# A change to a kernel

A Trainium2 kernel in Tile for eight cores. Each change is traced through the code before it is run; then its result is given, and at the end why.

## The inputs

From the reference program:

~~~python
D_MODEL = 1024
BATCH = 1
SEQ = 512
DEPTH = 2
D_MIX = D_MODEL
D_A = D_MIX // 2
N_HEADS_A = 8
HEAD_DIM_A = D_A // N_HEADS_A
CHUNK = 128
D_B = D_MIX - D_A
N_GROUPS_B = 8
HYENA_ORDER = 2
N_PROJ_B = HYENA_ORDER + 1
SHORT_K = 3
IN_COLS = 2 * D_A + N_PROJ_B * D_B
FILTER_EMB = 33
FILTER_BANDS = (FILTER_EMB - 1) // 2
FILTER_WIDTH = 64
FILTER_OUT_SCALE = 0.1
DECAY_TARGET = 1e-2
FAST_DECAY_PCT = 0.3
SLOW_DECAY_PCT = 1.5
MAX_DECAY = math.log(DECAY_TARGET) / FAST_DECAY_PCT
MIN_DECAY = math.log(DECAY_TARGET) / SLOW_DECAY_PCT
D_FF = 2816
HALF_STEP = 0.5
RMS_EPS = 1e-6
LN_EPS = 1e-5
kernel_name = 'hybrid_gmlp_hyena_macaron_encoder'
_drawn_inputs = setup_float32
def setup_float32(seed: int = 0) -> dict:
    key = jax.random.key(0)
    ks = iter(jax.random.split(key, 40))
    def nrm(shape, scale):
        return jax.random.normal(next(ks), shape, jnp.float32) * scale
    def gain(shape):
        return 1.0 + nrm(shape, 0.05)
    L = DEPTH
    return {
        'x': nrm((BATCH, SEQ, D_MODEL), 1.0),
        'ffn1_pre_g': gain((L, D_MODEL)),
        'ffn1_w_gate': nrm((L, D_MODEL, D_FF), D_MODEL ** -0.5),
        'ffn1_w_up': nrm((L, D_MODEL, D_FF), D_MODEL ** -0.5),
        'ffn1_w_down': nrm((L, D_FF, D_MODEL), D_FF ** -0.5),
        'ffn1_post_g': gain((L, D_MODEL)),
        'mix_pre_g': gain((L, D_MODEL)),
        'mix_w_in': nrm((L, D_MODEL, IN_COLS), D_MODEL ** -0.5),
        'gmlp_ln_g': gain((L, D_A)),
        'gmlp_ln_b': nrm((L, D_A), 0.02),
        'gmlp_w_s': nrm((L, N_HEADS_A, CHUNK, CHUNK), CHUNK ** -0.5),
        'gmlp_b_s': gain((L, N_HEADS_A, CHUNK)),
        'hy_conv_w': nrm((L, SHORT_K, N_PROJ_B * D_B), SHORT_K ** -0.5),
        'hy_conv_b': nrm((L, N_PROJ_B * D_B), 0.02),
        'hy_filt_w1': nrm((L, FILTER_EMB, FILTER_WIDTH), FILTER_EMB ** -0.5),
        'hy_filt_b1': nrm((L, FILTER_WIDTH), 0.1),
        'hy_filt_w2': nrm((L, FILTER_WIDTH, FILTER_WIDTH), FILTER_WIDTH ** -0.5),
        'hy_filt_b2': nrm((L, FILTER_WIDTH), 0.1),
        'hy_filt_w3': nrm((L, FILTER_WIDTH, FILTER_WIDTH), FILTER_WIDTH ** -0.5),
        'hy_filt_b3': nrm((L, FILTER_WIDTH), 0.1),
        'hy_filt_freq': gain((L, FILTER_WIDTH)),
        'hy_filt_w_out': nrm((L, FILTER_WIDTH, HYENA_ORDER * 2 * D_B), FILTER_OUT_SCALE * FILTER_WIDTH ** -0.5),
        'hy_skip': nrm((L, HYENA_ORDER, D_B), 0.5),
        'mix_w_out': nrm((L, D_MIX, D_MODEL), D_MIX ** -0.5),
        'mix_post_g': gain((L, D_MODEL)),
        'ffn2_pre_g': gain((L, D_MODEL)),
        'ffn2_w_gate': nrm((L, D_MODEL, D_FF), D_MODEL ** -0.5),
        'ffn2_w_up': nrm((L, D_MODEL, D_FF), D_MODEL ** -0.5),
        'ffn2_w_down': nrm((L, D_FF, D_MODEL), D_FF ** -0.5),
        'ffn2_post_g': gain((L, D_MODEL)),
    }
def setup_float32(seed=0):
    import zlib
    import numpy as np
    out = dict(_drawn_inputs(seed))
    spreads = {}
    factors = {'gmlp_ln_b': 4.33}
    for name, (base, spread) in spreads.items():
        noise = np.random.default_rng([zlib.crc32(name.encode()), seed]).standard_normal(out[name].shape)
        drawn = base * np.exp(spread * noise) if base else spread * noise
        out[name] = __import__('jax').numpy.asarray(drawn.astype(out[name].dtype))
    for name, factor in factors.items():
        out[name] = (out[name] * factor).astype(out[name].dtype)
    return out
def setup_inputs():
    return {k: jnp.asarray(v).astype(jnp.bfloat16) for k, v in setup_float32(0).items()}
~~~

## The kernel

This version passes the check below. Parts that the changes do not touch are left out, as marked.

~~~python
import math
import ml_dtypes
import numpy as np
import concourse.bass as bass
from concourse import mybir
BF = mybir.dt.bfloat16
F32 = mybir.dt.float32
ALU = mybir.AluOpType
ACTF = mybir.ActivationFunctionType
AX = mybir.AxisListType
GROUPS = [list(range(8))]
ALL8 = ("core_a", "core_b", "hbm")
L = 2
KM = [128, 128, 96]
TWO_PI = 2.0 * math.pi
MAGIC = 1.5 * 2.0**23
def input_shard_spec():
    col = (None, None, ALL8)
    return {
        "ffn1_w_gate": col, "ffn1_w_up": col, "ffn1_w_down": (None, ALL8, None),
        "ffn2_w_gate": col, "ffn2_w_up": col, "ffn2_w_down": (None, ALL8, None),
        "gmlp_ln_g": (None, ALL8), "gmlp_ln_b": (None, ALL8),
        "gmlp_w_s": (None, ALL8, None, None), "gmlp_b_s": (None, ALL8, None),
        "hy_skip": (None, None, ALL8),
    }
# ... lines 26 to 41 left out
        [np.eye(128).astype(bf).view(np.uint16), blk.astype(np.float32).view(np.uint16)], axis=1)
    mk = nc.inline_tensor
    return {
        "zT": mk(np.ascontiguousarray(z.T).astype(bf), name="c_zT"),
        "dec": mk(dec, name="c_dec"),
        "F": mk(fmat.astype(bf), name="c_F"),
        "FT": mk(np.ascontiguousarray(fmat.T).astype(bf), name="c_FT"),
        "c1": mk(c1.view(bf), name="c_c1"),
    }
def kq(j):
    return (j % 4) * 2 + j // 4
def weave(gen, points, hooks=None, finish=True):
    hooks = {} if hooks is None else hooks
    for i, p in enumerate(points):
        f = (lambda: next(gen, None)) if i + 1 < len(points) or not finish else (lambda: run(gen))
        hooks.setdefault(p, []).append(f)
    return hooks
def run(gen):
    for _ in gen:
        pass
class K:
    def __init__(self, tc, ins, outs):
        self.tc, self.nc, self.ins, self.out = tc, tc.nc, ins, outs[0]
        self.gates = {}
    def dep(self, later, earlier):
        self.tc.add_manual_dep(
            later.ins, earlier.ins.name,
            mybir.DependencyInfo(mybir.DependencyClass.Sync, mybir.DependencyReason.DATA),
            reason="pace",
        )
    def mm_tile(self, shape, dt=F32):
        return self.ps.tile(shape, dt, tag="mm", bufs=4, name="mmps")
    def warm(self, n, tag="wm"):
        ps = self.ps.tile([128, 512], F32, tag=tag, bufs=4 if tag == "mm" else 1, name="wm")
        for _ in range(n):
            self.nc.tensor.matmul(ps[:], lhsT=self.zeros[:, 0:128], rhs=self.zeros[:], start=True, stop=True)
    def load(self, dst, src, after=None):
        d = self.nc.sync.dma_start(out=dst, in_=src)
        if after is not None:
            self.dep(d, after)
        return d
    def table(self, func):
        t = self.sm.tile([128, 1], F32, tag="tab", bufs=1, name="tab")
        self.nc.scalar.activation(out=t[:], in_=self.mhalf, func=func)
    def ffn_weights(self, pre, l):
        p = self.wp
        wg = p.tile([128, 8, 352], BF, name=f"{pre}g{l}")
        wu = p.tile([128, 8, 352], BF, name=f"{pre}u{l}")
        wd = p.tile([128, 3, 1024], BF, name=f"{pre}d{l}")
        return wg, wu, wd
    def load_gu(self, pre, l, w, after=None, half=None, pieces=None):
        pieces = range(4) if half is None and pieces is None else pieces if half is None else (2 * half, 2 * half + 1)
        for i in pieces:
            k = i // 2 * 4
            dst, nm = ((w[0], "_w_gate"), (w[1], "_w_up"))[i % 2]
            src = self.ins[pre + nm][l].rearrange("(k p) n -> p k n", p=128)
            self.load(dst[:, k:k + 4, :], src[:, k:k + 4], after)
    def load_dn(self, pre, l, w, after=None):
        src = self.ins[pre + "_w_down"][l]
        self.load(w[2][:, 0:2, :], src[0:256, :].rearrange("(k p) n -> p k n", p=128), after)
        self.load(w[2][0:96, 2, :], src[256:352, :], after)
    def load_win(self, l, after=None):
        src = self.ins["mix_w_in"][l].rearrange("(k p) (b c) -> b p k c", p=128, c=512)
        for i, b in enumerate((2, 3, 0, 4, 1)):
            self.load(self.win[l][:, :, i], src[b][:, :, bass.ds(self.pid * 64, 64)], after)
    def load_wout(self, l, after=None):
        src = self.ins["mix_w_out"][l]
        self.load(self.wout[l][0:64, :], src[bass.ds(self.pid * 64, 64), :], after)
        self.load(self.wout[l][64:128, :], src[bass.ds(self.pid * 64 + 512, 64), :], after)
    def rsqrt(self, v, tag):
        r = self.sm.tile([128, 1], F32, tag=tag, bufs=2, name=tag)
        self.nc.gpsimd.tensor_tensor(out=r[:], in0=v, in1=self.mhalf, op=ALU.pow)
        return r
    def scaled(self, x, r2):
        h = self.sm.tile([128, 256], BF, tag="h", bufs=2, name="h")
        self.nc.vector.tensor_scalar(out=h[:], in0=x[:], scalar1=r2[:], scalar2=None, op0=ALU.mult)
        return h
    def send_h(self, half, h, pre_idx):
        nc, tc = self.nc, self.tc
        tp = [self.ps.tile([128, 128], BF, tag="bt", bufs=2, name="tp") for _ in range(2)]
        for u in range(2):
            nc.tensor.transpose(tp[u][:], h[:, u * 128:(u + 1) * 128], self.ident)
        hT = [self.sm.tile([128, 32, 4], BF, tag=f"hT{u}", bufs=2, name="hT") for u in range(2)]
        ev = self.ev[half]
        with tc.collective(replica_groups=GROUPS, shared_outs=[e[:] for e in ev], sems=2, stream=f"ag{half}") as cc:
            for u in range(2):
                g = self.cv[:, pre_idx * 8:(pre_idx + 1) * 8].rearrange("d (q u) -> d u q", u=2)[:, u, :]
                ev_done = nc.vector.tensor_tensor(
                    out=hT[u][:].rearrange("d x q -> d q x"), in0=tp[u][:].rearrange("d (q x) -> d q x", q=4),
                    in1=g.unsqueeze(2).broadcast_to([128, 4, 32]), op=ALU.mult,
                )
                n = cc.remote_dma_broadcast_einops(
                    ev[u][:], hT[u][:].rearrange("d x q -> d (x q)"), remote_sem=cc.sems[u], repeat="R p f -> S p R f")
            for u in range(2):
                cc.wait_inc(cc.sems[u], n, acquire=[ev[u][:]])
        return ev_done
    def norm_local(self, half):
        nc = self.nc
        xt, h0 = self.xt[half], self.h0[half]
        p = self.sm.tile([128, 2, 2], F32, tag="np", bufs=2, name="np")
        dg = []
        for t in range(2):
            for c in range(2):
                xs = xt[:, t, c * 512:(c + 1) * 512]
                acc = p[:, t, c:c + 1]
                if c == 1:
                    junk = self.sm.tile([128, 512], F32, tag="fa", bufs=1, name="fa")
                    nc.vector.scalar_tensor_tensor(out=junk[:], in0=xs, scalar=1.0 / 1024, in1=xs, op0=ALU.mult,
                                                   op1=ALU.mult, accum_out=acc)
                else:
                    junk = self.sm.tile([128, 512], BF, tag="junkN", bufs=2, name="junkN")
                    nc.scalar.activation(out=junk[:], in_=xs, func=ACTF.Square, scale=1.0 / 32, accum_out=acc)
        yield
        for t in range(2):
            v = self.sm.tile([128, 1], F32, tag="nv", bufs=2, name="nv")
            nc.vector.tensor_scalar(out=v[:], in0=p[:, t, 0:1], scalar1=p[:, t, 1:2], scalar2=1e-6,
                                    op0=ALU.add, op1=ALU.add)
            dg.append(self.rsqrt(v[:], "nr"))
        yield
        for t in range(2):
            d = self.sm.tile([128, 128], BF, tag="nd", bufs=2, name="nd")
            nc.vector.tensor_scalar(out=d[:], in0=self.ident, scalar1=dg[t][:], scalar2=None, op0=ALU.mult)
            dg[t] = d
        yield
        for t in range(2):
            ts = slice(t * 128, (t + 1) * 128)
            for g in range(2):
                ps = self.mm_tile([128, 4, 128])
                for i in range(4):
                    b = g * 4 + i
                    nc.tensor.matmul(ps[:, i, :], lhsT=xt[:, t, b * 128:(b + 1) * 128], rhs=dg[t][:], start=True, stop=True)
                if g == 0 or half == 1:
                    gs = slice(g * 4, g * 4 + 4)
                    nc.vector.tensor_tensor(out=h0[:, gs, ts], in0=ps[:],
                                            in1=self.cv[:, gs].unsqueeze(2).broadcast_to([128, 4, 128]), op=ALU.mult)
                else:
                    for i in range(4):
                        nc.scalar.activation(out=h0[:, 4 + i, ts], in_=ps[:, i, :], func=ACTF.Copy,
                                             scale=self.cv[:, 4 + i:5 + i])
            yield
    def own_norm(self):
        nc = self.nc
        st = self.sm.tile([128, 2], F32, tag="st0", bufs=1, name="st0")
        for half in range(2):
            nc.vector.tensor_copy(self.x[half][:], self.xb[half][:])
            junk = self.sm.tile([128, 256], BF, tag="junkA2", bufs=2, name="junkA2")
            nc.scalar.activation(out=junk[:], in_=self.xb[half][:], func=ACTF.Square, accum_out=st[:, half:half + 1])
        yield
        pm = self.ps.tile([128, 4], F32, tag="bt", bufs=2, name="pm")
        nc.tensor.matmul(pm[:, 0:2], lhsT=self.blk, rhs=st[:], start=True, stop=True)
        for half in range(2):
            nc.vector.tensor_scalar(out=self.msx[half][:], in0=pm[:, half:half + 1], scalar1=1e-6, scalar2=None, op0=ALU.add)
    def exchange(self, half, part):
        tc = self.tc
        rv = self.rv[half]
        with tc.collective(replica_groups=GROUPS, shared_outs=[r[:] for r in rv], sems=2, stream=f"rs{half}") as cc:
            for c in range(2):
                n = cc.remote_dma_broadcast_einops(
                    rv[c][:], part[c][:].rearrange("p q t n -> p (q t) n"), remote_sem=cc.sems[c],
                    rearrange="R (S p) f n -> S (f p) R n")
            for c in range(2):
                cc.wait_inc(cc.sems[c], n, acquire=[rv[c][:]])
    def sum_pe(self, rv, tag):
        s = self.mm_tile([128, 128]) if tag == "mm" else self.ps.tile([128, 128], F32, tag="bs", bufs=1, name="s")
        for r in range(8):
            self.summed = self.nc.tensor.matmul(s[:], lhsT=self.ident, rhs=rv[:, r, :], start=(r == 0), stop=(r == 7))
        return s
    def boundary(self, half, kind, l, pre_idx, fast=False, defer=False, late=True):
        nc = self.nc
        scale = 1.0 if kind == 1 else 0.5
        rv, x = self.rv[half], self.x[half]
        st = self.st[half]
        sx = self.sm.tile([128, 2, 2], F32, tag="sx", bufs=2, name="sx")
        sg = self.sm.tile([128, 256], F32, tag="sg", bufs=2, name="sg")
        junk = lambda t, dt: self.sm.tile([128, 128], dt, tag=t, bufs=2, name=t)
        cs = [slice(0, 128), slice(128, 256)]
        def square(c, s):
            nc.scalar.activation(out=junk("junkA", BF)[:], in_=s[:], func=ACTF.Square, accum_out=st[:, c:c + 1])
        def gained(c, s):
            nc.vector.scalar_tensor_tensor(out=sg[:, cs[c]], in0=s[:], scalar=scale, in1=self.post[kind][:, l, cs[c]],
                                           op0=ALU.mult, op1=ALU.mult)
        def cross(c):
            if pre_idx is not None:
                nc.scalar.activation(out=junk("junkA", BF)[:], in_=sg[:, cs[c]], func=ACTF.Square,
                                     accum_out=sx[:, 1, c:c + 1])
                nc.vector.scalar_tensor_tensor(out=junk("junkV", F32)[:], in0=sg[:, cs[c]], scalar=2.0, in1=x[:, cs[c]],
                                               op0=ALU.mult, op1=ALU.mult, accum_out=sx[:, 0, c:c + 1])
        if fast:
            s0 = self.sum_pe(rv[0], "mm")
            square(0, s0)
            gained(0, s0)
            yield
            s1 = self.sum_pe(rv[1], "bs")
            square(1, s1)
            gained(1, s1)
            cross(0)
            cross(1)
        else:
            s0 = self.sm.tile([128, 128], F32, tag="trs", bufs=2, name="trs")
            nc.vector.tensor_reduce(out=s0[:], in_=rv[0][:].rearrange("p r n -> p n r"), axis=AX.X, op=ALU.add)
            square(0, s0)
            gained(0, s0)
            cross(0)
            yield
            s1 = self.sum_pe(rv[1], "bs")
            square(1, s1)
            gained(1, s1)
            cross(1)
        yield
        pm = self.ps.tile([128, 4], F32, tag="bt", bufs=2, name="pm")
        nc.tensor.matmul(pm[:, 0:3], lhsT=self.blk, rhs=st[:], start=True, stop=True)
        v1 = self.sm.tile([128, 1], F32, tag="v1", bufs=2, name="v1")
        nc.vector.tensor_reduce(out=v1[:], in_=pm[:, 0:3], axis=AX.X, op=ALU.add)
        r = self.rsqrt(v1[:], "r1")
        if pre_idx is None:
            yield
            xo = self.sm.tile([128, 256], BF, tag="h", bufs=2, name="xo")
            nc.vector.scalar_tensor_tensor(out=xo[:], in0=sg[:], scalar=r[:], in1=x[:], op0=ALU.mult, op1=ALU.add)
            self.send_out(half, xo)
            return
        if not defer:
            yield
        pm2 = self.ps.tile([128, 4], F32, tag="bt", bufs=2, name="pm2")
        nc.tensor.matmul(pm2[:], lhsT=self.blk, rhs=sx[:].rearrange("p k c -> p (k c)"), start=True, stop=True)
        cx = self.sm.tile([128, 2], F32, tag="cx", bufs=2, name="cx")
        nc.vector.tensor_reduce(out=cx[:], in_=pm2[:].rearrange("p (k c) -> p k c", k=2), axis=AX.X, op=ALU.add)
        if defer:
            yield
            yield from self.send_unscaled(half, pre_idx, sg, r, cx)
            return
        t1 = self.sm.tile([128, 1], F32, tag="t1", bufs=2, name="t1")
        nc.vector.tensor_scalar(out=t1[:], in0=cx[:, 1:2], scalar1=r[:], scalar2=cx[:, 0:1], op0=ALU.mult, op1=ALU.add)
        v2 = self.sm.tile([128, 1], F32, tag="v2", bufs=2, name="v2")
        nc.vector.tensor_scalar(out=v2[:], in0=t1[:], scalar1=r[:], scalar2=self.msx[half][:], op0=ALU.mult, op1=ALU.add)
        r2 = self.rsqrt(v2[:], "r2")
        nc.vector.scalar_tensor_tensor(out=x[:], in0=sg[:], scalar=r[:], in1=x[:], op0=ALU.mult, op1=ALU.add)
        nc.gpsimd.tensor_copy(self.msx[half][:], v2[:])
        yield
        h = self.scaled(x, r2)
        if late:
            yield
        self.hT_done = self.send_h(half, h, pre_idx)
    def send_unscaled(self, half, pre_idx, sg, r, cx):
        nc, tc = self.nc, self.tc
        x = self.x[half]
        h = self.sm.tile([128, 256], BF, tag="h", bufs=2, name="h")
        for u in range(2):
            c = slice(u * 128, u * 128 + 128)
            nc.vector.scalar_tensor_tensor(out=h[:, c], in0=sg[:, c], scalar=r[:], in1=x[:, c], op0=ALU.mult, op1=ALU.add)
        self.hT_done = self.send_h(half, h, pre_idx)
        yield
        t1 = self.sm.tile([128, 1], F32, tag="t1", bufs=2, name="t1")
        nc.vector.tensor_scalar(out=t1[:], in0=cx[:, 1:2], scalar1=r[:], scalar2=cx[:, 0:1], op0=ALU.mult, op1=ALU.add)
        v2 = self.sm.tile([128, 1], F32, tag="v2", bufs=2, name="v2")
        nc.vector.tensor_scalar(out=v2[:], in0=t1[:], scalar1=r[:], scalar2=self.msx[half][:], op0=ALU.mult, op1=ALU.add)
        r2 = self.rsqrt(v2[:], "r2")
        nc.vector.scalar_tensor_tensor(out=x[:], in0=sg[:], scalar=r[:], in1=x[:], op0=ALU.mult, op1=ALU.add)
        d2 = self.sm.tile([32, 32], F32, tag="d2", bufs=2, name="d2")
        nc.gpsimd.tensor_scalar(out=d2[:], in0=self.ident[0:32, 0:32], scalar1=r2[0:32], scalar2=None, op0=ALU.mult)
        nc.gpsimd.tensor_copy(self.msx[half][:], v2[:])
        yield
        pr = self.mm_tile([128, 32])
        nc.tensor.matmul(pr[:], lhsT=self.ones32[:], rhs=d2[:], start=True, stop=True)
        mine = self.sm.tile([128, 32], F32, tag="rmine", bufs=2, name="rmine")
        nc.scalar.copy(out=mine[:], in_=pr[:])
        R = self.R
        with tc.collective(replica_groups=GROUPS, shared_outs=[R[:]], sems=1, stream=f"st{half}") as cc:
            n = cc.remote_dma_broadcast_einops(R[:], mine[:], remote_sem=cc.sems[0], repeat="R p f -> S p R f")
            cc.wait_inc(cc.sems[0], n, acquire=[R[:]])
    def send_out(self, half, xo):
        tc, nc = self.tc, self.nc
        ev = self.xt[half][:].rearrange("p t (r n) -> p (t r) n", r=4)
        with tc.collective(replica_groups=GROUPS, shared_outs=[ev], sems=1, stream=f"ag{half}") as cc:
            n = cc.remote_dma_broadcast_einops(ev, xo[:], remote_sem=cc.sems[0], repeat="R p f -> S p R f")
            cc.wait_inc(cc.sems[0], n, acquire=[ev])
    def store_out(self, half, after=None):
        nc, ev = self.nc, self.xt[half][:].rearrange("p t (r n) -> p (t r) n", r=4)
        dst = self.out[0, half * 256:(half + 1) * 256, :].rearrange("(r s) (q n) -> q s r n", r=8, q=4)
        for q in range(4):
            eng = nc.sync if q % 2 == 0 or half == 0 else nc.scalar
            d = eng.dma_start(out=dst[q], in_=ev[q * 32:q * 32 + 32])
            if after is not None:
                self.dep(d, after)
    def tok(self, half, j):
        return self.ev[half][j // 4][:].rearrange("p r (x q) -> p (r x) q", q=4)[:, :, j % 4]
    def hview(self, half, j, first):
        src = self.h0[half][:, j, :] if first else self.tok(half, j)
        return src.rearrange("p (r t x) -> p t r x", r=8, t=2)
    def ffn_half(self, w, half, kind, l, hooks, R=None):
        nc = self.nc
        wg, wu, wd = w
# ... lines 333 to 336 left out
        aT = self.sm.tile([128, 3, 256], BF, tag=f"aT{half}", bufs=1, name="aT")
        point = 0
        def at():
            nonlocal point
            self.last = mm
            for f in hooks.get(point, ()):
                f()
            point += 1
        for m in range(3):
            M = KM[m]
            for i, wt in enumerate((wg, wu)):
# ... lines 348 to 355 left out
                if i == 0:
                    sil = self.sm.tile([128, 256], BF, tag="sil", bufs=3, name="sil")
                    pre = ps
                    if R is not None:
                        pre = self.sm.tile([128, 256], F32, tag="gpre", bufs=2, name="gpre")
# ... lines 361 to 370 left out
        def down(ps, k, i, qs):
            K = KM[k]
            nc.tensor.matmul(ps, lhsT=aT[:K, k, (i % 2) * 128:(i % 2) * 128 + 128], rhs=self.cols(wd[:K, k, :], i // 2)[:, qs],
                             start=(k == 0), stop=(k == 2))
# ... lines 375 to 396 left out
    def part_tiles(self, half):
        return [self.sm.tile([128, 4, 2, 128], BF, tag=f"part{half}{c}", bufs=1, name="part") for c in range(2)]
    def cols(self, w, c):
        return w.rearrange("k (q c n) -> k c q n", q=4, c=2)[:, c]
    def put_part(self, part, ps, i, act=(0,)):
        o = part[i // 2][:, :, i % 2, :]
        src = ps[:].rearrange("p (a n) -> p a n", a=4)
        if i in act:
            self.nc.scalar.copy(out=o, in_=src)
        else:
            self.nc.vector.tensor_copy(o, src)
    def in_a(self, l, half):
        nc, w = self.nc, self.win[l]
        ps = self.mm_tile([128, 256])
        for j in range(8):
            nc.tensor.matmul(ps[:], lhsT=w[:, kq(j), 0:2, :],
                             rhs=self.tok(half, j), start=(j == 0), stop=(j == 7))
        nc.vector.tensor_copy(self.p01[:, 1 + half * 256:1 + (half + 1) * 256], ps[:])
    def in_v(self, l, half):
        nc, w = self.nc, self.win[l]
        ps = self.mm_tile([128, 2, 64])
        for t in range(2):
            for j in range(8):
                nc.tensor.matmul(ps[:, t, :], lhsT=self.tok(half, j)[:, t * 128:(t + 1) * 128],
                                 rhs=w[:, kq(j), 4, :], start=(j == 0), stop=(j == 7))
        return ps
    def gelu_v(self, half, ps):
        self.nc.scalar.activation(out=self.vg[half][:], in_=ps[:], func=ACTF.Gelu)
    def stats_v(self, half):
        nc, tc = self.nc, self.tc
        vg = self.vg[half]
        vst = self.sm.tile([128, 4], F32, tag=f"vst{half}", bufs=1, name="vst")
        nc.vector.tensor_reduce(out=vst[:, 0:2], in_=vg[:], axis=AX.X, op=ALU.add)
        sq = self.sm.tile([128, 2, 64], F32, tag="vsq", bufs=2, name="vsq")
        nc.vector.tensor_tensor(out=sq[:], in0=vg[:], in1=vg[:], op=ALU.mult)
        nc.vector.tensor_reduce(out=vst[:, 2:4], in_=sq[:], axis=AX.X, op=ALU.add)
        va = self.vall[half]
        with tc.collective(replica_groups=GROUPS, shared_outs=[va[:]], sems=1, stream=f"st{half}") as cc:
            n = cc.remote_dma_broadcast_einops(va[:], vst[:], remote_sem=cc.sems[0], repeat="R p f -> S p R f")
            cc.wait_inc(cc.sems[0], n, acquire=[va[:]])
    def in_b(self, l, half):
        nc, w = self.nc, self.win[l]
        ps = self.mm_tile([128, 256])
        for j in range(8):
            mm = nc.tensor.matmul(ps[:], lhsT=w[:, kq(j), 2:4, :],
                                  rhs=self.tok(half, j), start=(j == 0), stop=(j == 7))
        nc.scalar.copy(out=self.p2[64:128, 1 + half * 256:1 + (half + 1) * 256], in_=ps[64:128, :])
        nc.scalar.activation(out=self.ug[:, half * 256:(half + 1) * 256], in_=ps[0:64, :], func=ACTF.Gelu)
        self.gates[("in", l, half)] = mm
    def conv01(self, l, lo, hi):
        nc = self.nc
        ps = self.mm_tile([128, hi - lo, 128])
        for n in range(lo, hi):
            for k in range(3):
                nc.tensor.matmul(ps[:, n - lo, :], lhsT=self.p01[:, n * 128 + k:n * 128 + k + 128],
                                 rhs=self.dg[:, l * 3 + k, :], start=(k == 0), stop=(k == 2))
        for c in (slice(0, 64), slice(64, 128)):
            nc.vector.tensor_tensor(out=self.zc[:, lo:hi, c], in0=ps[:, :, c],
                                    in1=self.cb[:, l:l + 1, c].broadcast_to([128, hi - lo, 64]), op=ALU.add)
    def conv2(self, l, half):
        nc = self.nc
        hs = slice(64, 128)
        lo, hi = (0, 255) if half == 0 else (255, 512)
        ps = self.mm_tile([128, 512])
        for k in range(3):
            nc.tensor.matmul(ps[:, 0:hi - lo], lhsT=self.dg[hs, 6 + l * 3 + k, :], rhs=self.p2[hs, lo + k:hi + k],
                             start=(k == 0), stop=(k == 2))
        nc.scalar.activation(out=self.p2c[hs, lo:hi], in_=ps[hs, 0:hi - lo], func=ACTF.Identity,
                             bias=self.cv[hs, 60 + l:61 + l])
    def gmlp_norm(self, half):
        nc = self.nc
        tl = lambda n, w: self.sm.tile([128, w], F32, tag=n, bufs=2, name=n)
# ... lines 469 to 481 left out
        vn = self.sm.tile([128, 2, 64], BF, tag="vn", bufs=2, name="vn")
# ... lines 483 to 486 left out
    def gmlp_mix(self, l, half, vn):
        nc = self.nc
        ps = self.mm_tile([128, 2, 128])
        for t in range(2):
            nc.tensor.matmul(ps[0:64, t, :], lhsT=vn[:, t, :], rhs=self.wsT[:, l, :], start=True, stop=True)
        return ps
    def gmlp_gate(self, l, half, ps):
        nc = self.nc
        tg = self.sm.tile([64, 2, 128], F32, tag="tg", bufs=2, name="tg")
        nc.vector.scalar_tensor_tensor(
            out=tg[:], in0=ps[0:64], scalar=self.cv[0:64, 60 + l:61 + l],
            in1=self.E[:, l, :].unsqueeze(1).broadcast_to([64, 2, 128]), op0=ALU.mult, op1=ALU.add)
        nc.vector.tensor_tensor(out=self.ym_view(half, slice(0, 64)),
                                in0=tg[:].rearrange("p n (r t x) -> p (n r) t x", t=2, x=16),
                                in1=self.ug[:, half * 256:(half + 1) * 256].rearrange("p (r t x) -> p r t x", t=2, x=16),
                                op=ALU.mult)
    def ym_view(self, half, rows):
        return self.ym[rows, half].rearrange("c t (r x) -> c r t x", r=8)
    def spectrum_mul(self, l, o, z, fill=None):
        nc = self.nc
        Us = []
        for g in range(2):
            U = self.mm_tile([128, 2, 2, 64])
# ... lines 510 to 517 left out
        for g in range(2):
            Ub = self.sm.tile([128, 2, 2, 64], BF, tag="hU", bufs=2, name="hU")
# ... lines 520 to 524 left out
        for g in range(2):
            Ub = Ubs[g]
            A = self.sm.tile([128, 2, 2, 64], BF, tag="hA", bufs=2, name="hA")
            B = self.sm.tile([128, 2, 2, 64], BF, tag="hB", bufs=2, name="hB")
            Y = self.sm.tile([128, 2, 2, 64], BF, tag=f"hY{g}", bufs=2, name="hY")
# ... lines 530 to 536 left out
    def hyena1(self, l, fill, late):
# ... lines 538 to 544 left out
        z1 = self.sm.tile([128, 4, 64], BF, tag="z1", bufs=1, name="z1")
# ... lines 546 to 569 left out
        for half in range(2):
            self.gate2(half, y2)
    def gate2(self, half, y2):
        c = slice(half * 256, half * 256 + 256)
        self.nc.vector.tensor_tensor(out=self.ym_view(half, slice(64, 128)),
                                     in0=y2[half][64:128, :].rearrange("p (r t x) -> p r t x", t=2, x=16),
                                     in1=self.p2c[64:128, c].rearrange("p (r t x) -> p r t x", t=2, x=16), op=ALU.mult)
    def out_proj(self, l, half):
        nc = self.nc
        part = self.part_tiles(half)
        for i in range(4):
            ps = self.mm_tile([128, 512])
            nc.tensor.matmul(ps[:], lhsT=self.ym[:, half, i % 2, :], rhs=self.cols(self.wout[l][:], i // 2),
                             start=True, stop=True)
            self.put_part(part, ps, i, (0, 2))
        self.exchange(half, part)
    def filters(self):
# ... lines 587 to 589 left out
        for i in range(3):
            ps = self.ps.tile([128, 512], F32, tag="wm", bufs=1, name="fps")
            nc.tensor.matmul(ps[:], lhsT=lhs, rhs=h[:], start=True, stop=True)
            a = self.sm.tile([128, 512], F32, tag="fa", bufs=1, name="fa")
            nc.scalar.activation(out=a[:], in_=ps[:], func=ACTF.Identity, scale=self.fq[:], bias=self.fb[:, i:i + 1])
            yield
            k = self.sm.tile([128, 512], F32, tag="fk", bufs=1, name="fk")
            nc.vector.tensor_scalar(out=k[:], in0=a[:], scalar1=MAGIC, scalar2=MAGIC, op0=ALU.add, op1=ALU.subtract)
            nc.gpsimd.tensor_tensor(out=a[:], in0=a[:], in1=k[:], op=ALU.subtract)
            yield
            h = self.sm.tile([128, 512], BF, tag="fh", bufs=2, name="fh")
            nc.scalar.activation(out=h[:], in_=a[:], func=ACTF.Sin, scale=6.283185)
            if i < 2:
                lhs = self.fwb[:, i, :]
            self.fh = h
            yield
    def prep_taps(self):
        nc = self.nc
        self.fwp = self.cp.tile([128, 2, 2, 2, 64], BF, name="fwp")
        w = self.fwo[:].rearrange("r (o d) c -> r d o c", d=2)
        for k, j, sign in ((0, 0, 1.0), (0, 1, 1.0), (1, 0, 1.0), (1, 1, -1.0)):
            d = nc.gpsimd.tensor_scalar(out=self.fwp[:, k, j], in0=w[:, k], scalar1=sign, scalar2=None, op0=ALU.mult)
            self.dep(d, self.last)
    def taps(self, l, split=False):
# ... lines 614 to 616 left out
        sd = self.sm.tile([128, 4, 2, 2, 64], BF, tag="fs", bufs=2, name="fs")
        flat = lambda t: t.rearrange("r j o c -> r (j o c)")
        pss = []
        for n2 in range(2):
            ps = self.ps.tile([128, 2, 2, 2, 64], F32, tag="wm", bufs=1, name="tapps") if n2 == 0 or not split else \
# ... lines 622 to 627 left out
            if split:
                pss.append(ps)
                yield
            else:
                self.taps_out(l, sd, n2, ps)
                yield
        if split:
            self.taps_out(l, sd, 1, pss[1])
            yield
            self.taps_out(l, sd, 0, pss[0])
        self.tap = sd
    def taps_out(self, l, sd, n2, ps):
# ... lines 640 to 645 left out
        if n2 == 0:
            lag0 = self.sm.tile([1, 2, 64], F32, tag="lag0", bufs=1, name="lag0")
# ... lines 648 to 652 left out
    def spectrum(self, l):
        nc = self.nc
        sd = self.tap
        for c, dst in enumerate((self.Kr[l], self.Ki[l])):
            ps = self.mm_tile([128, 4, 2, 64])
            for j in range(4):
                for n in range(4):
                    nc.tensor.matmul(ps[:, j].rearrange("p o c -> p (o c)"),
                                     lhsT=self.F[:, n, (c * 4 + j) * 128:(c * 4 + j + 1) * 128],
                                     rhs=sd[:, n, c].rearrange("p o c -> p (o c)"), start=(n == 0), stop=(n == 3))
                if j == 1:
                    yield
            nc.scalar.mul(out=dst[:], in_=ps[:].rearrange("p j o c -> p o j c"), mul=1.0 / 512)
            yield
    def setup_first(self, C, w):
        nc, ins = self.nc, self.ins
        cp = self.cp
        self.xt = [cp.tile([128, 2, 1024], BF, name=f"xt{h}") for h in range(2)]
        self.h0 = [cp.tile([128, 8, 256], BF, name=f"h0{h}") for h in range(2)]
        def load_x(half, t):
            r = half * 256 + t * 128
            self.load(self.xt[half][:, t, :], ins["x"][0, r:r + 128, :])
        self.mhalf4 = cp.tile([128, 4], F32, name="mhalf4")
        nc.gpsimd.memset(self.mhalf4[:], -0.5)
        self.mhalf = self.mhalf4[:, 0:1]
        c1 = cp.tile([128, 384], BF, name="c1")
        V1 = cp.tile([16, 128], BF, name="V1")
# ... lines 680 to 688 left out
        self.zeros = cp.tile([128, 512], BF, name="zeros")
        nc.gpsimd.memset(self.zeros[:], 0.0)
        self.zT = cp.tile([33, 512], BF, name="zT")
        nc.gpsimd.dma_start(out=self.zT[:], in_=C["zT"][:, :])
        fw1 = cp.tile([33, 2, 64], BF, name="fw1")
# ... lines 694 to 697 left out
        self.xb = [cp.tile([128, 256], BF, name=f"xb{h}") for h in range(2)]
        self.x = [cp.tile([128, 256], F32, name=f"x{h}") for h in range(2)]
        self.msx = [cp.tile([128, 1], F32, name=f"msx{h}") for h in range(2)]
# ... lines 701 to 704 left out
        self.cv = cp.tile([128, 128], F32, name="cv")
        psv = self.ps.tile([128, 128], BF, tag="bt", bufs=2, name="psv")
# ... lines 707 to 710 left out
        for half in range(2):
            self.st.append(cp.tile([128, 3], F32, name=f"st{half}"))
            nc.gpsimd.memset(self.st[half][:, 2:3], 256e-6)
        run(first)
    def load_own(self):
        for half in range(2):
            src = self.ins["x"][0, half * 256:(half + 1) * 256, :].rearrange("(r s) (q n) -> r q s n", r=8, q=4)
            self.load(self.xb[half][:], src[bass.ds(self.pid, 1)].rearrange("r q s n -> (r q) s n"))
    def loads_mid(self, C, after, dn):
# ... lines 720 to 722 left out
        def ld(dst, src):
            nonlocal n
            self.load(dst, src, after)
            n += 1
            if n == 4:
                self.load_gu("ffn1", 0, self.w0, pieces=(1, 3))
# ... lines 729 to 731 left out
        VR = self.VR = cp.tile([64, 128], BF, name="VR")
        nc.gpsimd.memset(VR[:], 0.0)
        self.post = {}
        def post(kind, nm):
            t = cp.tile([128, 2, 256], BF, name="post_" + nm)
            for l in range(2):
                ld(t[:, l, :], ins[nm][l].rearrange("(q n) -> q n", q=4).unsqueeze(1).broadcast_to([4, 32, 256]))
            self.post[kind] = t
        for i, nm in enumerate(("hy_filt_b1", "hy_filt_b2", "hy_filt_b3", "hy_filt_freq")):
            ld(VR[46 + i:47 + i, :], ins[nm].rearrange("l w -> (l w)").unsqueeze(0))
        ld(VR[0:16, :], ins["mix_pre_g"].rearrange("l (k p) -> (l k) p", p=128))
        ld(VR[16:32, :], ins["ffn2_pre_g"].rearrange("l (k p) -> (l k) p", p=128))
        ld(VR[32:38, :].rearrange("r (b c) -> r b c", b=2), cw[:, 0:2, P64])
        ld(VR[38:44, 64:128], cw[:, 2, P64])
        ld(VR[44:46, 64:128], cbv[:, 2, P64])
        ld(VR[44:46, 0:64], ins["gmlp_ln_g"][:, :])
        self.load_late()
        self.fwr = cp.tile([128, 2, 64], BF, name="fwr")
        for i, nm in enumerate(("hy_filt_w2", "hy_filt_w3")):
            ld(self.fwr[:, i, :], ins[nm].rearrange("l w v -> (l w) v"))
        dn()
        self.load_own()
        post(0, "ffn1_post_g")
        self.fwo = cp.tile([128, 4, 64], BF, name="fwo")
        ld(self.fwo[:], ins["hy_filt_w_out"].rearrange("l w (a c) -> (l w) a c", c=512)[:, :, P64])
        self.dec = cp.tile([128, 4, 64], F32, name="dec")
        ld(self.dec[:], C["dec"][:, P64].rearrange("(n p) c -> p n c", p=128))
        self.skip = cp.tile([1, 2, 2, 64], BF, name="skip")
        ld(self.skip[:], ins["hy_skip"][:, :, :].unsqueeze(0))
        for kind, nm in ((1, "mix_post_g"), (2, "ffn2_post_g")):
            post(kind, nm)
        self.cb = cp.tile([128, 2, 128], BF, name="cb")
        for l in range(2):
            ld(self.cb[:, l, :].rearrange("p (b c) -> p b c", b=2), cbv[l, 0:2, P64].partition_broadcast(128))
        self.lnb = cp.tile([128, 2, 64], BF, name="lnb")
        ld(self.lnb[:], ins["gmlp_ln_b"][:, :].partition_broadcast(128))
        self.ws = cp.tile([128, 2, 128], BF, name="ws")
        ld(self.ws[:], ins["gmlp_w_s"][:, 0].rearrange("l m c -> m l c"))
        self.bs = cp.tile([1, 2, 128], BF, name="bs")
        ld(self.bs[:], ins["gmlp_b_s"].rearrange("l h m -> h l m"))
    def prep_cols(self):
        nc, cp = self.nc, self.cp
        psv = self.ps.tile([128, 128], BF, tag="bt", bufs=2, name="psv")
        nc.tensor.transpose(psv[:, 0:64], self.VR[:], self.ident[0:64, 0:64])
        nc.vector.tensor_copy(self.cv[:, 16:80], psv[:, 0:64])
        self.fq = cp.tile([128, 1], F32, name="fq")
        nc.vector.tensor_scalar(out=self.fq[:], in0=self.cv[:, 65:66], scalar1=1.0 / TWO_PI, scalar2=None, op0=ALU.mult)
        self.fb = cp.tile([128, 3], F32, name="fb")
        nc.vector.tensor_scalar(out=self.fb[:], in0=self.cv[:, 62:65], scalar1=self.fq[:], scalar2=None, op0=ALU.mult)
        self.fwb = cp.tile([128, 2, 128], BF, name="fwb")
        nc.gpsimd.memset(self.fwb[:], 0.0)
    def prep_fwb(self):
        nc = self.nc
        for l in range(2):
            c = slice(l * 64, l * 64 + 64)
            nc.vector.tensor_copy(self.fwb[c, :, c], self.fwr[c])
    def prep_diag(self, l, part):
        for k in range(3):
            i = part * 6 + l * 3 + k
            eng = self.nc.vector if l == 0 else self.nc.gpsimd
            d = eng.tensor_scalar(out=self.dg[:, i, :], in0=self.ident, scalar1=self.cv[:, 48 + i:49 + i],
                                  scalar2=None, op0=ALU.mult)
            if l:
                self.dep(d, self.last)
    def prep_mix(self):
        nc, cp = self.nc, self.cp
        self.wsT = cp.tile([128, 2, 128], BF, name="wsT")
        pst = self.ps.tile([128, 2, 128], BF, tag="wm", bufs=1, name="pst")
        for l in range(2):
            nc.tensor.transpose(pst[:, l, :], self.ws[:, l, :], self.ident)
        nc.vector.tensor_copy(self.wsT[:], pst[:])
        ones = cp.tile([1, 64], BF, name="ones")
        nc.gpsimd.memset(ones[:], 1.0)
        yield
        self.E = cp.tile([64, 2, 128], F32, name="E")
        pse = self.ps.tile([64, 2, 128], F32, tag="wm", bufs=1, name="pse")
        for l in range(2):
            nc.tensor.matmul(pse[:, l, :], lhsT=self.lnb[:, l, :], rhs=self.wsT[:, l, :], start=True, stop=False)
            nc.tensor.matmul(pse[:, l, :], lhsT=ones[:], rhs=self.bs[:, l, :], start=False, stop=True)
        nc.vector.tensor_copy(self.E[:], pse[:])
    def load_rows(self, dst, src, after):
        n = dst.shape[1]
        for k in range(0, n, n // 2):
            self.load(dst[:, k:k + n // 2], src[k * 128:(k + n // 2) * 128, :].rearrange("(k p) f -> p k f", p=128), after)
    def build(self):
        nc, tc, ins = self.nc, self.tc, self.ins
        C = _constants(nc)
        E = mybir.EngineType
        with tc.sbuf_pool(name="wp", bufs=1) as self.wp, tc.sbuf_pool(name="cp", bufs=1) as self.cp, \
                tc.sbuf_pool(name="sm", bufs=1) as self.sm, tc.psum_pool(name="ps", bufs=1) as self.ps, \
                tc.manual_schedule(engines={E.PE, E.Activation, E.DVE}):
            cp = self.cp
            W = {}
            for l in range(2):
                for pre in ("ffn1", "ffn2"):
                    W[pre, l] = W[pre, 0] if pre == "ffn1" and l else self.ffn_weights(pre, l)
            self.win = [self.wp.tile([128, 8, 5, 64], BF, name=f"win{l}") for l in range(2)]
            self.wout = [self.wp.tile([128, 1024], BF, name=f"wout{l}") for l in range(2)]
            self.F = self.wp.tile([128, 4, 1024], BF, name="F")
            self.FT = self.wp.tile([128, 8, 512], BF, name="FT")
            self.Kr = [self.wp.tile([128, 2, 4, 64], BF, name=f"Kr{l}") for l in range(2)]
            self.Ki = [self.wp.tile([128, 2, 4, 64], BF, name=f"Ki{l}") for l in range(2)]
            self.ev = [[cp.tile([128, 8, 128], BF, name=f"ev{h}{u}") for u in range(2)] for h in range(2)]
            self.rv = [[cp.tile([128, 8, 128], BF, name=f"rv{h}{c}") for c in range(2)] for h in range(2)]
            self.p01 = cp.tile([128, 514], BF, name="p01")
            self.p2 = cp.tile([128, 514], BF, name="p2")
            self.p2c = cp.tile([128, 512], BF, name="p2c")
            self.ug = cp.tile([64, 512], BF, name="ug")
            self.vg = [cp.tile([128, 2, 64], F32, name=f"vg{h}") for h in range(2)]
            self.R = cp.tile([128, 8, 32], F32, name="R")
            self.ones32 = cp.tile([32, 128], F32, name="ones32")
            nc.gpsimd.memset(self.ones32[:], 1.0)
            self.vall = [cp.tile([128, 8, 4], F32, name=f"vall{h}") for h in range(2)]
            self.zc = cp.tile([128, 4, 128], BF, name="zc")
            self.ym = cp.tile([128, 2, 2, 128], BF, name="ym")
            self.dg = cp.tile([128, 12, 128], BF, name="dg")
            self.w0 = W["ffn1", 0]
            self.setup_first(C, W["ffn1", 0])
            self.loads_mid(C, None, lambda: self.load_dn("ffn1", 0, W["ffn1", 0]))
            for t in (self.p01, self.p2):
                nc.gpsimd.memset(t[:, 0:1], 0.0)
                nc.gpsimd.memset(t[:, 513:514], 0.0)
            BP = (2, 4, 7, 8, 12, 13)
            for l in range(2):
                w = W["ffn1", l]
                mid = (lambda: self.load_win(l, self.last), lambda: self.load_wout(l, self.last))
                add = lambda hooks, p, *f: hooks.setdefault(p, []).extend(f)
                diag = [lambda q=q, l=l: self.prep_diag(l, q) for q in range(2)]
                if l == 0:
                    tp = self.taps(l)
                if l == 0:
                    hooks = {6: [self.prep_cols], 9: [self.prep_fwb]}
                    flt = self.filters()
                    weave(self.norm_local(1), (6, 8, 10, 11, 12), hooks)
                    step = lambda: next(flt, None)
                    for p in (7, 8, 12, 13, 14, 16):
                        add(hooks, p, step)
                else:
                    hooks = weave(self.boundary(1, 2, 0, 1), BP, {2: [mid[0]], 9: [mid[1]]})
                    add(hooks, 3, lambda: self.prep_diag(1, 1))
                part = self.ffn_half(w, 0, 0, l, hooks)
                self.exchange(0, part)
                hooks = weave(self.boundary(0, 0, l, 2 + l), BP)
                if l == 0:
                    add(hooks, 3, mid[0])
                    add(hooks, 6, lambda: self.load_rows(self.F, C["F"], self.last))
                    add(hooks, 0, self.prep_taps)
                    for p in (2, 4, 6):
                        add(hooks, p, step)
                    weave(self.own_norm(), (0, 2), hooks)
                    weave(self.prep_mix(), (5, 13), hooks)
                    add(hooks, 3, diag[0])
                    add(hooks, 5, diag[1])
                    weave(tp, (8, 11), hooks)
                else:
                    pass
                add(hooks, 9, lambda: self.table(ACTF.Gelu))
                part = self.ffn_half(w, 1, 0, l, hooks)
                self.exchange(1, part)
                bn = self.boundary(1, 0, l, 2 + l, fast=True, late=False)
                sp = self.spectrum(l)
                self.in_a(l, 0)
                next(bn)
                next(sp)
                next(bn)
                if l == 0:
                    self.load_wout(l, self.summed)
                    self.load_rows(self.FT, C["FT"], self.summed)
                next(bn)
                ps = self.in_v(l, 0)
                next(bn)
                self.gelu_v(0, ps)
                self.in_b(l, 0)
                run(bn)
                self.stats_v(0)
                w = W["ffn2", l]
                self.load_gu("ffn2", l, w, after=self.hT_done, pieces=(0,))
                self.conv01(l, 0, 1)
                run(sp)
                self.in_a(l, 1)
                ps = self.in_v(l, 1)
                self.gelu_v(1, ps)
                vn = [self.gmlp_norm(0)]
                self.conv01(l, 1, 4)
                self.stats_v(1)
                def fill1():
                    self.in_b(l, 1)
                    self.conv2(l, 0)
                    g = self.gates["in", l, 1]
                    self.load_gu("ffn2", l, w, after=g, pieces=(1, 2, 3))
                    self.load_dn("ffn2", l, w, after=g)
                self.hyena1(l, fill1, (lambda: vn.append(self.gmlp_norm(1)),
                                       lambda: self.gmlp_gate(l, 0, self.gmlp_mix(l, 0, vn[0]))))
                mx = []
                def fill2():
                    self.conv2(l, 1)
                    mx.append(self.gmlp_mix(l, 1, vn[1]))
                    self.warm(4)
                self.hyena2(l, fill2, lambda: self.gmlp_gate(l, 1, mx[0]))
                self.table(ACTF.Silu)
                self.out_proj(l, 0)
                self.out_proj(l, 1)
                bn = self.boundary(0, 1, l, 4 + l, fast=True, defer=True)
                bb = self.boundary(1, 1, l, 4 + l, fast=True)
                fill = (lambda n: next(tp)) if l == 0 else self.warm
                if l == 0:
                    tp = self.taps(1, split=True)
                self.warm(1)
                next(bn)
                next(bn)
                fill(2)
                next(bn)
                fill(2)
                if l:
                    self.warm(2, "mm")
                next(bn)
                next(bn)
                next(bb)
                next(bb)
                self.warm(3, "wm" if l else "mm")
                hooks = {0: [lambda: next(bb), lambda: run(bn)]}
                if l == 0:
                    add(hooks, 0, lambda: next(tp))
                weave(bb, (0, 5, 9), hooks)
                if l == 0:
                    add(hooks, 1, lambda: self.load_gu("ffn1", 1, W["ffn1", 1], self.last, half=0))
                    add(hooks, 2, lambda: run(tp))
                part = self.ffn_half(w, 0, 2, l, hooks, self.R)
                self.exchange(0, part)
                hooks = weave(self.boundary(0, 2, l, 1 if l == 0 else None), BP if l == 0 else (3, 5, 7, 8))
                if l == 0:
                    add(hooks, 2, lambda: self.load_gu("ffn1", 1, W["ffn1", 1], self.last, half=1))
                    add(hooks, 3, lambda: self.prep_diag(1, 0))
                    add(hooks, 4, lambda: self.load_dn("ffn1", 1, W["ffn1", 1], self.last))
                part = self.ffn_half(w, 1, 2, l, hooks)
                self.exchange(1, part)
            bn = self.boundary(1, 2, 1, None, fast=True)
            next(bn)
            next(bn)
            self.store_out(0, self.summed)
            run(bn)
            self.store_out(1)
def kernel(tc, ins, outs):
    K(tc, ins, outs).build()
~~~

## The check

Each version is built for the chip and then run in the instruction-level simulator with its race detector on. The run must end, and the outputs must be finite and agree with the reference within bounds. A version can fail by a data race, a semaphore race, a deadlock, NaN or inf, wrong values, a read of memory that it has not written, or a refusal by the build. The simulator fills memory that was never written with NaN and refuses most reads of bytes that still belong to an earlier tile. Tile gives a tile its slot at its first write; tiles of one tag take their slots in the order in which the code first writes them, while other ready work may be reordered; a deadlock over slots is found when the kernel is built.

## Change 1, to the kernel above

~~~diff
--- before.py
+++ after.py
@@ -184,6 +184,8 @@
         st = self.sm.tile([128, 2], F32, tag="st0", bufs=1, name="st0")
         for half in range(2):
             nc.vector.tensor_copy(self.x[half][:], self.xb[half][:])
+        yield
+        for half in range(2):
             junk = self.sm.tile([128, 256], BF, tag="junkA2", bufs=2, name="junkA2")
             nc.scalar.activation(out=junk[:], in_=self.xb[half][:], func=ACTF.Square, accum_out=st[:, half:half + 1])
         yield
@@ -876,18 +878,20 @@
                     add(hooks, 3, mid[0])
                     add(hooks, 6, lambda: self.load_rows(self.F, C["F"], self.last))
                     add(hooks, 0, self.prep_taps)
-                    for p in (2, 4, 6):
+                    hooks[2].insert(0, step)
+                    for p in (3, 5):
                         add(hooks, p, step)
-                    weave(self.own_norm(), (0, 2), hooks)
+                    weave(self.own_norm(), (0, 4, 7), hooks)
                     weave(self.prep_mix(), (5, 13), hooks)
-                    add(hooks, 3, diag[0])
-                    add(hooks, 5, diag[1])
                     weave(tp, (8, 11), hooks)
                 else:
                     pass
                 add(hooks, 9, lambda: self.table(ACTF.Gelu))
                 part = self.ffn_half(w, 1, 0, l, hooks)
                 self.exchange(1, part)
+                if l == 0:
+                    for q in range(2):
+                        diag[q]()
                 bn = self.boundary(1, 0, l, 2 + l, fast=True, late=False)
                 sp = self.spectrum(l)
                 self.in_a(l, 0)
~~~

### Trace

1. Diff, in order.
 - `own_norm` gains a `yield` and a second `for half` loop. The copies into `self.x` become part one and the `Square` activations into `st0` (tags `st0`, `junkA2`) part two; the `pm` matmul (PSUM tag `bt`) and `msx` become part three.
 - The filter steps in the second layer-0 FFN half move from points 2, 4, 6 to 2 (front of the list), 3, 5. Tags `wm`, `fa`, `fk`, `fh`.
 - `own_norm` is woven at (0, 4, 7) instead of (0, 2).
 - Both `prep_diag(0, q)` calls leave points 3 and 5 and run after `self.exchange(1, part)`. They write `dg` rows 0–2 and 6–8.

2. Does the generator end on its last hook? `weave` gives every point `next` except the last, which gets `run(gen)`. With two yields: point 0 does the copies, point 4 the squares, point 7 the matmul and both `msx` writes. All three parts run.

3. Who reads `x[0]` first? The boundary is woven at `BP = (2, 4, 7, 8, 12, 13)` and is neither fast nor deferred. Point 2 runs `cross(0)`, which reads `x[:, 0:128]`; point 4 runs `cross(1)`. The copy `nc.vector.tensor_copy(self.x[half][:], self.xb[half][:])` stays at point 0, ahead of both. The update of `x` at point 8 cannot disturb the delayed squares, since those read `self.xb`.

4. Is `msx[0]` written before its first read? The third boundary call, at point 7, traces `pm`, `v1` and `r1`, then stops at `if not defer: yield`. The fourth, at point 8, traces `v2` with `scalar2=self.msx[half][:]`. The `own_norm` ending is at point 7, after that point's boundary call. DVE writes `msx[0]` in point 7 and reads it in point 8, so the margin is one point and the order is right. `msx[1]` is read only by `boundary(1, ...)`, traced after the whole half.

5. Can the moved `pm` lock the `bt` tag, with `bufs=2`? The first writes near there are boundary `pm` (point 7), own `pm` (7), `pm2` (8), then the two `tp` tiles (13). Boundary `pm` is released by the `v1` reduction, traced before own `pm`; own `pm` by the two `msx` instructions, traced before `pm2`. Each release lies earlier in the PE and DVE order than the tile that needs the slot, so no cycle forms. Two live tiles are separate PSUM tiles in separate banks. `st0` and the two `junkA2` tiles are first written at point 4, and the matmul reading `st` follows at 7; both columns are then written.

6. `hooks[2].insert(0, step)`: does key 2 exist? `weave(self.boundary(0, 0, l, 2 + l), BP)` created it with the boundary call, so the insert succeeds and the filter step precedes the boundary there.

7. Do the filter steps still finish before `taps`? The generator has three yields in each of three rounds. The first half takes six steps, at 7, 8, 12, 13, 14, 16, ending round `i = 1`. Point 2 makes `fps` and `a`; point 3 makes `k` and the GpSimd subtraction; point 5 makes the `Sin` result and sets `self.fh`. `taps` is woven at (8, 11). Its opening lines are left out, but it now starts three points after `self.fh` is set, formerly two.

8. Does `wm` (`bufs=1`) clash? First writes are `fps` at 2, `pst` at 5, `tapps` at 8 and 11, `pse` at 13: the former sequence. `fps` is read by the `Identity` activation in its own step, ahead of `pst`. For `fa`, `norm_local(1)` used the tag in the preceding half; here `a` lasts from point 2 to `Sin` at 5, with its GpSimd update at 3 as a traced dependence.

9. Is `dg` ready for its readers? `conv01(l, 0, 1)` reads rows 0–2 and comes after `self.in_b(l, 0)`; `conv2` reads 6–8 inside `fill1`. Both follow the new loop. The lambdas bind `q` and `l`, and `cv[:, 48 + i]` for i up to 8 was filled by `prep_cols` in the first half. For l = 0 the engine is `nc.vector` and `if l:` skips `self.dep`. The two-operand form with SBUF operands at partition 0 is unchanged. Layer 1 never called `diag`, and its own `prep_diag(1, ...)` hooks stay.

10. Could the DVE diagonals stall the exchange? They need only `ident` and `cv`, so nothing remote holds them. The boundary's DVE work follows later.

11. The operands, shapes and tile sizes are the same; only positions change. Parts of `ffn_half`, `filters` and `taps` are left out, but no printed line there conflicts. The riskiest access is the read of `msx[0]` at point 8, closed by the `run(gen)` at point 7. The forecast is a pass.

Verdict before the run: it passes the check (chance of passing: 94 in 100).

### Result

The version passed the check.

## Why change 1 passed

A near version read memory that it had not written, or went out of bounds:

~~~text
concourse.bass_interp.WorkerFailure: Worker process crashed during simulation: 1 (exit code 1), 2 (exit code 1), 4 (exit code 1), 5 (exit code 1), 8 (exit code 1)
Worker 1 raised RuntimeError: Attempt to read data for sbuf tensor x0_175 (id: 59) accessed memory that's uninitialized
(The other workers' errors are in this exception's `raised`, and on stderr.)
~~~

From that version to this one:

~~~diff
--- before.py
+++ after.py
@@ -185,4 +185,6 @@
         for half in range(2):
             nc.vector.tensor_copy(self.x[half][:], self.xb[half][:])
+        yield
+        for half in range(2):
             junk = self.sm.tile([128, 256], BF, tag="junkA2", bufs=2, name="junkA2")
             nc.scalar.activation(out=junk[:], in_=self.xb[half][:], func=ACTF.Square, accum_out=st[:, half:half + 1])
@@ -880,5 +882,5 @@
                     for p in (3, 5):
                         add(hooks, p, step)
-                    weave(self.own_norm(), (4, 7), hooks)
+                    weave(self.own_norm(), (0, 4, 7), hooks)
                     weave(self.prep_mix(), (5, 13), hooks)
                     weave(tp, (8, 11), hooks)
~~~

The easiest break was the first read of `self.x[0]`. `boundary(0, 0, l, 2 + l)` is neither fast nor deferred, so its first call, at point 2, runs `cross(0)`, whose `in1=x[:, cs[c]]` reads columns 0 to 127. The only earlier writer is `nc.vector.tensor_copy(self.x[half][:], self.xb[half][:])` in `own_norm`.

The change moves the squares to point 4 and the `pm` matmul to point 7. The added `yield`, with `weave(self.own_norm(), (0, 4, 7), hooks)`, keeps the copies at point 0, ahead of that read.

The near version has no such `yield` and weaves at (4, 7). Its copies are traced at point 4, after both `cross(0)` at point 2 and the boundary's own call at point 4, which was added to the hooks first. Its message, "sbuf tensor x0_175 (id: 59) accessed memory that's uninitialized", names that tile. It gives no instruction, but the only printed reads of `x[0]` traced before those copies are `cross(0)` and then `cross(1)`.

The deciding rule is that Tile takes its dependences from the traced order: a read traced before its writer gets no wait on it, and the later write waits for that read.

`msx[0]` is also safe: `own_norm` ends at point 7, and the boundary reads it as `scalar2=self.msx[half][:]` at point 8. `dg` is filled before `conv01(l, 0, 1)`.

On a chip. No chip run of this version is shown, and a pass in the simulator leaves that open.

The trace in hindsight. The forecast was right. Step 3 decided it: copies at point 0, reads of `x[0]` at points 2 and 4. Recounted, the six boundary calls fall at 2, 4, 7, 8, 12 and 13, and the three `own_norm` parts at 0, 4 and 7. The filter count in step 7 also holds: six steps in the first half, then 2, 3 and 5. Step 11 named the `msx[0]` read as the riskiest; the near version's run shows `x[0]`, closed in step 3, to be a real risk too. Steps 7 and 8 rested partly on the left-out opening and inner lines of `taps`, and step 9 on unseen lines of `hyena1`; the pass settles those in the simulator.

To carry over. When a generator woven into hook points is delayed or split, list for each tile it first writes the earliest point that reads it, and check that the writing part still runs at an earlier point.
